# A change to a kernel

A Trainium2 kernel in Tile. Each change is traced through the code before it is run; then its result is given, and at the end why.

## The inputs

From the reference program:

~~~python
D_MODEL = 1024
BATCH = 1
SEQ = 512
DEPTH = 1
DEC_BATCH = 1
DEC_SEQ = 1024
PAST_LEN = 128
N_FOURIER_GROUPS = 4
FOURIER_GROUP_DIM = 128
FOURIER_WIDTH = N_FOURIER_GROUPS * FOURIER_GROUP_DIM
N_RET_HEADS = 8
RET_QK_DIM = 64
RET_V_DIM = 128
RET_QK_WIDTH = N_RET_HEADS * RET_QK_DIM
RET_V_WIDTH = N_RET_HEADS * RET_V_DIM
CHUNK = 128
ROPE_THETA = 10000.0
D_FF = 2816
CONV_WIDTH = 3
NORM_EPS = 1e-6
GN_EPS = 1e-5
IN_SPLITS = [FOURIER_WIDTH, RET_QK_WIDTH, RET_QK_WIDTH, RET_V_WIDTH, RET_V_WIDTH, D_MODEL, D_MODEL]
IN_WIDTH = sum(IN_SPLITS)
kernel_name = "hybrid_fnet_retention_convglu_encoder"
_drawn_inputs = setup_inputs
def setup_inputs(seed: int = 0) -> dict:
    key = jax.random.key(seed)
    ks = jax.random.split(key, 16)
    f32 = jnp.float32
    gamma0 = 1.0 - 2.0 ** (-5.0 - np.arange(N_RET_HEADS, dtype=np.float32))
    logit0 = jnp.asarray(np.log(gamma0 / (1.0 - gamma0)).astype(np.float32))
    decay_logit = logit0[None, None, :] + 0.05 * jax.random.normal(ks[7], (DEPTH, 2, N_RET_HEADS), f32)
    return {
        "x_prompt": jax.random.normal(ks[0], (BATCH, SEQ, D_MODEL), f32),
        "x_sample": jax.random.normal(ks[1], (DEC_BATCH, DEC_SEQ, D_MODEL), f32),
        "norm1_g": 1.0 + 0.02 * jax.random.normal(ks[2], (DEPTH, D_MODEL), f32),
        "w_in": jax.random.normal(ks[3], (DEPTH, D_MODEL, IN_WIDTH), f32) * D_MODEL ** -0.5,
        "w_four_proj": jax.random.normal(ks[4], (DEPTH, FOURIER_WIDTH, D_MODEL), f32) * FOURIER_WIDTH ** -0.5,
        "w_ret_proj": jax.random.normal(ks[5], (DEPTH, RET_V_WIDTH, D_MODEL), f32) * RET_V_WIDTH ** -0.5,
        "w_out": jax.random.normal(ks[6], (DEPTH, D_MODEL, D_MODEL), f32) * D_MODEL ** -0.5,
        "ret_decay_logit": decay_logit,
        "norm2_g": 1.0 + 0.02 * jax.random.normal(ks[8], (DEPTH, D_MODEL), f32),
        "w_up": jax.random.normal(ks[9], (DEPTH, D_MODEL, 2 * D_FF), f32) * D_MODEL ** -0.5,
        "conv_w": jax.random.normal(ks[10], (DEPTH, CONV_WIDTH, D_FF), f32) * CONV_WIDTH ** -0.5,
        "conv_b": 0.01 * jax.random.normal(ks[11], (DEPTH, D_FF), f32),
        "w_down": jax.random.normal(ks[12], (DEPTH, D_FF, D_MODEL), f32) * D_FF ** -0.5,
        "final_norm_g": 1.0 + 0.02 * jax.random.normal(ks[13], (D_MODEL,), f32),
    }
def setup_inputs(seed=0):
    import zlib
    import numpy as np
    out = dict(_drawn_inputs(seed))
    spreads = {}
    factors = {'norm1_g': 3.409, 'norm2_g': 4.077, 'conv_b': 23.395, 'final_norm_g': 7.509}
    for name, (base, spread) in spreads.items():
        noise = np.random.default_rng([zlib.crc32(name.encode()), seed]).standard_normal(out[name].shape)
        drawn = base * np.exp(spread * noise) if base else spread * noise
        out[name] = __import__('jax').numpy.asarray(drawn.astype(out[name].dtype))
    for name, factor in factors.items():
        out[name] = (out[name] * factor).astype(out[name].dtype)
    return out
~~~

## The kernel

This version passes the check below.

~~~python
from contextlib import ExitStack
import numpy as np
import concourse.bass as bass
from concourse import mybir
F32 = mybir.dt.float32
F32R = mybir.dt.float32r
AF = mybir.ActivationFunctionType
ALU = mybir.AluOpType
PSUM = bass.MemoryType.PSUM
DRAM = bass.MemoryType.DRAM
P = 128
KD = 8
TC = 512
FF = 22
HEADS = 8
EPS = 1e-6
GN_EPS = 1e-5
LOG2E = 1.4426950408889634
SEQS = ((0, 4, 0, 1), (4, 8, 1, 2))
SL_F, SL_GA, SL_GRET, SL_QKV, SL_GB = 0, 4, 12, 20, 36
SL_RP, SL_WO, SL_UP, SL_DN = 44, 52, 60, 104
N_SLABS = 126
C_ID, C_CS, C_POS, C_SEL, C_END = 0, 128, 256, 260, 388
R_A1, R_A2, R_COS, R_SIN, R_END = 0, 128, 256, 512, 1024
V_G1, V_G2, V_GF, V_CW, V_CB, V_DL, V_END = 0, 8, 16, 24, 90, 112, 128
def emit(ctx, tc, x, wsl, wfour, tab, cst, rcst, vec, out):
    nc = tc.nc
    const = ctx.enter_context(tc.tile_pool(name="const", bufs=1))
    dram = ctx.enter_context(tc.tile_pool(name="spill", bufs=1, space=DRAM))
    upool = ctx.enter_context(tc.tile_pool(name="u", bufs=24))
    psp = ctx.enter_context(tc.tile_pool(name="ps", bufs=8, space=PSUM))
    def bank(cols=512):
        t = psp.tile([P, 512], F32, name="bank", tag="bank")
        return t if cols == 512 else t[:, :cols]
    cs = const.tile([P, C_END], F32, name="cs")
    vc = const.tile([P, V_END], F32, name="vc")
    ones = const.tile([P, 1], F32, name="ones")
    nc.gpsimd.memset(ones, 1.0)
    mhalf = const.tile([P, 8], F32, name="mhalf")
    nc.gpsimd.memset(mhalf, -0.5)
    two = const.tile([P, 1], F32, name="two")
    nc.gpsimd.memset(two, 2.0)
    ident = cs[:, C_ID:C_ID + P]
    nc.sync.dma_start(vc, vec)
    def spill(name):
        return dram.tile([P, TC], F32, name=name, tag=name)
    ma_d = [[spill(f"ma{n}_{t}") for t in range(3)] for n in range(KD)]
    sb_d = [[spill(f"sb{n}_{t}") for t in range(3)] for n in range(KD)]
    og_d = [[spill(f"og{n}_{t}") for t in range(3)] for n in range(KD)]
    x2_d = [[spill(f"xx{n}_{t}") for t in range(3)] for n in range(KD)]
    def utile(kind, dtype=F32R):
        return upool.tile([P, TC], dtype, name=kind, tag=kind)
    def split(h, l, src):
        nc.scalar.copy(h, src)
        nc.vector.tensor_tensor(l, src, h.bitcast(F32), op=ALU.subtract)
    state = {}
    def tmp(name):
        pool, tag, bufs = state["tmp"]
        return pool.tile([P, TC], F32, name=name, tag=tag, bufs=bufs)
    def slab(src, cols=1024):
        pool = state["w"]
        r = pool.tile([P, 1032], F32, name="wr", tag="wr", bufs=2)
        l = pool.tile([P, 1032], F32R, name="wl", tag="wl", bufs=state["nw"])
        h = pool.tile([P, 1032], F32R, name="wh", tag="wh", bufs=state["nw"])
        nc.sync.dma_start(r[:, :cols], src)
        split(h[:, :cols], l[:, :cols], r[:, :cols])
        return h, l
    def wslab(i):
        return slab(wsl[i])
    def mm3(o, lh, ll, rh, rl, first, last):
        nc.tensor.matmul(o, lh, rh, start=first, stop=False)
        nc.tensor.matmul(o, ll, rh, start=False, stop=False)
        nc.tensor.matmul(o, lh, rl, start=False, stop=last)
    def proj_steps(ps, w, act):
        for k in range(KD):
            c = slice(k * P, (k + 1) * P)
            mm3(ps, w[0][:, c], w[1][:, c], act[0][k], act[1][k], k == 0, k == KD - 1)
            if k in (2, 5):
                yield
    def proj(w, act):
        ps = bank()
        for _ in proj_steps(ps, w, act):
            pass
        return ps
    def rstd_cols(acc):
        ps = bank(4)
        for c in range(4):
            nc.tensor.matmul(ps[:, c:c + 1], acc[:, c * P:(c + 1) * P], ones, start=True, stop=True)
        v = const.tile([P, 4], F32, name="nv", tag="nv", bufs=1)
        r = const.tile([P, 4], F32, name="nr", tag="nr", bufs=9)
        nc.vector.tensor_scalar(v, ps, 1.0 / 1024.0, EPS, op0=ALU.mult, op1=ALU.add)
        nc.gpsimd.tensor_tensor(r, v, mhalf[:, 0:4], op=ALU.pow)
        return r
    def rstd_rows(r):
        ps = bank()
        for c in range(4):
            nc.tensor.matmul(ps[:, c * P:(c + 1) * P], r[:, c:c + 1].broadcast_to([P, P]), ident,
                             start=True, stop=True)
        return ps
    class SumSq:
        def __init__(self, first=None):
            self.acc, self.first = None, first
        def add(self, src):
            sq = self.first if self.acc is None and self.first is not None else tmp("sq")
            nc.scalar.activation(sq, src, AF.Square)
            if self.acc is None:
                self.acc = sq
            else:
                nc.vector.tensor_tensor(self.acc, self.acc, sq, op=ALU.add)
    bctx = ExitStack()
    rc = bctx.enter_context(tc.tile_pool(name="rc", bufs=1, reuse_waits="tile"))
    state.update(w=bctx.enter_context(tc.tile_pool(name="wB", bufs=1, reuse_waits="tile")), nw=5)
    fctx = ExitStack()
    pqp = fctx.enter_context(tc.tile_pool(name="pq", bufs=1, side="right", reuse_waits="tile"))
    f1ctx = ExitStack()
    fp = f1ctx.enter_context(tc.tile_pool(name="f1", bufs=13, side="right", reuse_waits="tile"))
    state["tmp"] = fp, "f2", 13
    u = [None] * 3
    rcol, rrow = [None] * 3, [None] * 3
    class Prep:
        def __init__(self, t):
            self.t = t
            self.ss = SumSq(rc.tile([P, R_END], F32, name="rs", tag="rs")[:, :TC] if t == 0 else None)
            self.xs = []
            u[t] = ([], [])
        def load(self, k):
            xs = tmp("xs") if self.t == 2 else utile(("uh", "ul")[self.t], F32)
            nc.sync.dma_start(xs, x[self.t, k])
            g = vc[:, V_G1 + k:V_G1 + k + 1]
            h, l = utile("uh"), utile("ul")
            nc.scalar.activation(h, xs, AF.Identity, scale=g)
            nc.vector.scalar_tensor_tensor(l, xs, g, h.bitcast(F32), op0=ALU.mult, op1=ALU.subtract)
            u[self.t][0].append(h)
            u[self.t][1].append(l)
            self.xs.append(xs)
        def square(self):
            self.ss.add(self.xs.pop(0))
        def both(self):
            for k in range(KD):
                self.load(k)
                self.square()
        def cols(self):
            rcol[self.t] = rstd_cols(self.ss.acc)
        def rows(self):
            ps = rstd_rows(rcol[self.t])
            rrow[self.t] = rc.tile([P, TC], F32, name=f"rrow{self.t}")
            nc.scalar.copy(rrow[self.t], ps)
    def f_slab(pr, kk):
        return wslab(SL_F + 2 * pr + kk)
    def f_mm(ps, g, t, k):
        c = slice((k % 4) * 256 + g % 2 * P, (k % 4) * 256 + (g % 2 + 1) * P)
        w = wf[g // 2][k // 4]
        mm3(ps, w[0][:, c], w[1][:, c], u[t][0][k], u[t][1][k], k == 0, k == KD - 1)
    ft = {}
    def f_evac(t, g, ps):
        ft[t, g] = fp.tile([P, TC], F32, name="ft", tag="f2")
        nc.scalar.copy(ft[t, g], ps)
    def f_proj(t, g):
        ps = bank()
        for k in range(KD):
            f_mm(ps, g, t, k)
        f_evac(t, g, ps)
    pq = {}
    z64 = [[fp.tile([P, n, 4], F32R, name=f"z64{i}{n}", bufs=1) for i in range(2)] for _, n, _, _ in SEQS]
    def channel_dft(si, pr):
        c0, ncs, t0, nt = SEQS[si]
        zt = []
        for c2 in range(ncs // 2):
            ps = bank()
            zh = fp.tile([P, 512], F32R, name="zh", tag="f2")
            zl = fp.tile([P, 512], F32R, name="zl", tag="f2")
            for j in range(2):
                c = 2 * c2 + j
                b = slice(j * 256, (j + 1) * 256)
                o = ps[:, b].rearrange("p (q g j) -> p q g j", q=2, g=2)
                for gi in range(2):
                    src = ft[t0 + c // 4, 2 * pr + gi]
                    nc.tensor.matmul(o[:, :, gi], src[:, (c % 4) * P:(c % 4 + 1) * P],
                                     cs[:, C_CS:C_CS + P], start=True, stop=True)
                r = rcol[t0 + c // 4][:, c % 4:c % 4 + 1]
                nc.scalar.activation(zh[:, b], ps[:, b], AF.Identity, scale=r)
                nc.vector.scalar_tensor_tensor(zl[:, b], ps[:, b], r, zh.bitcast(F32)[:, b],
                                               op0=ALU.mult, op1=ALU.subtract)
            for z, zz in ((zh, z64[si][0]), (zl, z64[si][1])):
                nc.vector.tensor_copy(zz[:, 2 * c2:2 * c2 + 2, 2 * pr:2 * pr + 2],
                                      z.bitcast(F32).rearrange("p (c q x) -> p c q x", c=2, q=2)[:, :, 1, 0:128:64])
            zt.append((zh, zl))
        return zt
    def sequence_dft(si, zts):
        c0, ncs, t0, nt = SEQS[si]
        spans = nt
        acc = {pr: [[bank(258) for _ in range(spans)] for _ in range(2)] for pr in zts}
        acc64 = [bank(258) for _ in range(spans)] if 1 in zts else []
        per = 4 // (2 * spans)
        for c in range(ncs):
            if c % per == 0:
                th, tl = slab(tab[si * 2 + c // per], 1032)
            b = (c % 2) * 256
            for pr, zt in zts.items():
                zh, zl = zt[c // 2]
                for q in range(2):
                    for s in range(spans):
                        col = ((c % per) * 2 * spans + q * spans + s) * 258
                        m = slice(b + q * P, b + (q + 1) * P)
                        args = (th[:, col:col + 258], tl[:, col:col + 258], c == 0, c == ncs - 1)
                        mm3(acc[pr][q][s], zh[:, m], zl[:, m], *args)
                        if q == 0 and pr == 1:
                            mm3(acc64[s][0:4], z64[si][0][:, c], z64[si][1][:, c], *args)
        w = spans * 258
        for pr in zts:
            for q in range(2):
                h = pqp.tile([P, w], F32R, name=f"pq{si}{pr}{q}h")
                l = pqp.tile([P, w], F32R, name=f"pq{si}{pr}{q}l")
                for s in range(spans):
                    m = slice(s * 258, (s + 1) * 258)
                    split(h[:, m], l[:, m], acc[pr][q][s])
                pq[si, pr, q] = h, l
        if not acc64:
            return
        m64 = fp.tile([P, 516], F32, name="m64", tag="m64", bufs=1)
        n64 = pqp.tile([P, w], F32R, name=f"n64{si}")
        for s in range(spans):
            nc.scalar.copy(m64[0:4, s * 258:(s + 1) * 258], acc64[s][0:4])
        for s in range(spans):
            m = slice(s * 258, (s + 1) * 258)
            ps = bank(258)
            nc.tensor.matmul(ps, cs[0:4, C_SEL:C_SEL + P], m64[0:4, m], start=True, stop=True)
            nc.scalar.copy(n64[:, m], ps)
            nc.vector.tensor_tensor(n64[32:64, m], ps[32:64], n64.bitcast(F32)[32:64, m], op=ALU.subtract)
        pq[si, 64] = n64
    preps = [Prep(0)]
    preps[0].load(0)
    wf = [[f_slab(0, 0)], [f_slab(1, 0)]]
    for k in range(1, KD):
        preps[0].load(k)
    for pr in range(2):
        wf[pr].append(f_slab(pr, 1))
    for k in range(KD):
        preps[0].square()
    nc.sync.dma_start(cs, cst)
    fps = [bank() for _ in range(4)]
    for k in range(KD):
        for g in range(4):
            f_mm(fps[g], g, 0, k)
    preps[0].cols()
    for g in range(4):
        f_evac(0, g, fps[g])
    preps.append(Prep(1))
    preps[1].both()
    f_proj(1, 0)
    z00 = channel_dft(0, 0)
    f_proj(1, 1)
    z01 = channel_dft(0, 1)
    preps[1].cols()
    preps.append(Prep(2))
    preps[2].both()
    sequence_dft(0, {0: z00, 1: z01})
    f_proj(2, 0)
    f_proj(2, 1)
    preps[2].cols()
    rs = rc.tile([P, R_END], F32, name="rs", tag="rs")
    nc.sync.dma_start(rs, rcst)
    def small(name, cols=16):
        return rc.tile([P, cols], F32, name=name)
    dl = vc[:, V_DL:V_DL + 16]
    a = const.tile([P, 16], F32, name="nv", tag="nv", bufs=1)
    e, z, z2, pl, l2 = (small(n) for n in ("de", "dz", "dz2", "dp", "dl2"))
    nc.vector.scalar_tensor_tensor(a, dl, -1.0, dl, op0=ALU.mult, op1=ALU.max)
    nc.vector.tensor_scalar(a, a, -LOG2E, None, op0=ALU.mult)
    nc.gpsimd.tensor_tensor(e, two.broadcast_to([P, 16]), a, op=ALU.pow)
    nc.vector.tensor_scalar(z, e, 2.0, None, op0=ALU.add)
    nc.vector.reciprocal(z2, z)
    nc.vector.tensor_tensor(z, e, z2, op=ALU.mult)
    nc.vector.tensor_tensor(z2, z, z, op=ALU.mult)
    nc.vector.tensor_scalar(pl, z2, 2.0 / 19.0, None, op0=ALU.mult)
    for m in (17, 15, 13, 11, 9, 7, 5, 3):
        nc.vector.scalar_tensor_tensor(pl, pl, 2.0 / m, z2, op0=ALU.add, op1=ALU.mult)
    nc.vector.scalar_tensor_tensor(pl, pl, 2.0, z, op0=ALU.add, op1=ALU.mult)
    nc.vector.tensor_scalar(z, dl, 0.0, None, op0=ALU.min)
    nc.vector.tensor_tensor(z, z, pl, op=ALU.subtract)
    nc.vector.tensor_scalar(l2, z, LOG2E, None, op0=ALU.mult)
    ex = rc.tile([P, 2, 2, 8], F32, name="ex")
    for which in range(2):
        for d in range(2):
            col = C_POS + 2 * which + d
            nc.vector.tensor_scalar(ex[:, which, d], l2[:, 8 * d:8 * d + 8], cs[:, col:col + 1], None, op0=ALU.mult)
    qk_dec = rc.tile([P, 2, 2, 8], F32, name="qk_dec")
    nc.gpsimd.tensor_tensor(qk_dec.rearrange("p a b c -> p (a b c)"), two.broadcast_to([P, 32]),
                            ex.rearrange("p a b c -> p (a b c)"), op=ALU.pow)
    nc.vector.tensor_scalar(qk_dec[:, 0], qk_dec[:, 0], 0.125, None, op0=ALU.mult)
    gx = small("gx", 8)
    nc.vector.tensor_scalar(gx[0:64], l2[0:64, 0:8], 128.0, None, op0=ALU.mult)
    nc.vector.tensor_scalar(gx[64:128], l2[64:128, 8:16], 128.0, None, op0=ALU.mult)
    g128 = small("g128", 8)
    nc.gpsimd.tensor_tensor(g128, two.broadcast_to([P, 8]), gx, op=ALU.pow)
    decD, decT = {}, {}
    def decay_d(hp):
        D = rc.tile([P, 2, P], F32, name="D", tag="D", bufs=4)
        for i in range(2):
            h = 2 * hp + i
            nc.vector.tensor_scalar(D[:, i], rs[:, R_A1:R_A1 + P], l2[:, h:h + 1], None, op0=ALU.mult)
            nc.vector.scalar_tensor_tensor(D[:, i], rs[:, R_A2:R_A2 + P], l2[:, 8 + h:9 + h], D[:, i],
                                           op0=ALU.mult, op1=ALU.add)
        D = D.rearrange("p h n -> p (h n)")
        decD[hp] = D
        for q in range(4):
            m = slice(64 * q, 64 * (q + 1))
            nc.gpsimd.tensor_tensor(D[:, m], two.broadcast_to([P, 64]), D[:, m], op=ALU.pow)
    def decay_t(hp):
        TD = rc.tile([P, 2, P], F32, name="TD", tag="TD", bufs=2)
        ps = bank(256)
        for i in range(2):
            h = 2 * hp + i
            nc.vector.tensor_copy(TD[:, i].rearrange("p (d j) -> p d j", d=2),
                                  qk_dec[:, 0, :, h].unsqueeze(2).broadcast_to([P, 2, 64]))
            nc.tensor.transpose(ps[:, i * P:(i + 1) * P], TD[:, i], ident)
        decT[hp] = TD.rearrange("p h n -> p (h n)")
        nc.vector.tensor_copy(decT[hp], ps)
    for hp in range(4):
        decay_d(hp)
    z10 = channel_dft(1, 0)
    for g in (2, 3):
        for t in (1, 2):
            f_proj(t, g)
    sequence_dft(1, {0: z10})
    sequence_dft(1, {1: channel_dft(1, 1)})
    for q in preps:
        q.rows()
    f1ctx.close()
    def gate(pool, tag, ps, t):
        sg = pool.tile([P, TC], F32, name="sg", tag=tag)
        nc.vector.tensor_tensor(sg, ps, rrow[t], op=ALU.mult)
        nc.scalar.activation(sg, sg, AF.Sigmoid)
        return sg
    f2ctx = ExitStack()
    f2 = f2ctx.enter_context(tc.tile_pool(name="f2", bufs=2, side="right", reuse_waits="tile"))
    for n in range(KD):
        wp = state["w"]
        ra = wp.tile([P, 1032], F32, name="wr", tag="wr", bufs=2)
        rb = f2.tile([P, 512], F32, name="rb", tag="rb")
        wl = wp.tile([P, 1032], F32R, name="wl", tag="wl", bufs=state["nw"])
        wh = wp.tile([P, 1032], F32R, name="wh", tag="wh", bufs=state["nw"])
        nc.sync.dma_start(ra[:, :640], wfour[n, :, 0:640])
        nc.sync.dma_start(rb[:, :512], wfour[n, :, 640:1152])
        nc.vector.tensor_tensor(ra[:, 0:256], ra[:, 0:256], rb[:, 0:256], op=ALU.add)
        nc.vector.tensor_tensor(ra[:, 256:512], ra[:, 256:512], rb[:, 256:512], op=ALU.subtract)
        split(wh[:, :640], wl[:, :640], ra[:, :640])
        nc.vector.tensor_copy(wh[64:96, 512:640], wl[64:96, 512:640])
        br = f2.tile([P, 3 * TC], F32, name="br", tag="br")
        for si, (c0, ncs, t0, nt) in enumerate(SEQS):
            S = nt * TC
            b = br[:, t0 * TC:t0 * TC + S]
            for s in range(nt):
                m = slice(s * 258, (s + 1) * 258)
                pe, po = bank(258), bank(258)
                for q, ps in ((0, pe), (1, po)):
                    for pr in range(2):
                        c = slice((2 * q + pr) * P, (2 * q + pr + 1) * P)
                        h, l = pq[si, pr, q]
                        mm3(ps, wh[:, c], wl[:, c], h[:, m], l[:, m], pr == 0, q == 1 and pr == 1)
                    if q == 0:
                        nc.tensor.matmul(ps, wh[:, 512:640], pq[si, 64][:, m], start=False, stop=True)
                ob = f2.tile([P, 258], F32, name="ob", tag="ob")
                nc.scalar.copy(ob, po)
                lo = s * 258
                hi = min(lo + 258, S // 2 + 1)
                nc.vector.tensor_tensor(b[:, lo:hi], pe[:, :hi - lo], ob[:, :hi - lo], op=ALU.add)
                rl, rh = max(lo, 1), min(hi, S // 2)
                nc.vector.tensor_tensor(b[:, S - rl:S - rh:-1], pe[:, rl - lo:rh - lo], ob[:, rl - lo:rh - lo],
                                        op=ALU.subtract)
        wga = wslab(SL_GA + n)
        for t in range(3):
            sg = gate(f2, "sga", proj(wga, u[t]), t)
            nc.vector.tensor_tensor(sg, sg, br[:, t * TC:(t + 1) * TC], op=ALU.mult)
            nc.sync.dma_start(ma_d[n][t], sg)
    f2ctx.close()
    fctx.close()
    sides = []
    def drive(main):
        for _ in main:
            for sd in list(sides):
                if next(sd, sides) is sides:
                    sides.remove(sd)
    rctx = ExitStack()
    rp = rctx.enter_context(tc.tile_pool(name="ret", bufs=2, side="right", reuse_waits="tile"))
    qbds = []
    for i in range(2):
        qbd = rp.tile([P, 2, P], F32, name=f"qbd{i}", tag=f"qbd{i}", bufs=1)
        nc.gpsimd.memset(qbd, 0.0)
        qbds.append(qbd)
    turn = [0]
    class Seq:
        def __init__(self, hp, si):
            self.hp, self.si = hp, si
            self.S, self.qd, self.os = {}, {}, {}
            self.st = None
        def s_tile(self, c):
            if c not in self.S:
                self.S[c] = rp.tile([P, 256], F32, name="S", tag="S", bufs=8)
            return self.S[c]
    def ret_chunk(sq, c, ps):
        hp = sq.hp
        c0, ncs, t0, nt = SEQS[sq.si]
        S = sq.S
        pr = rp.tile([P, 512], F32, name="pr", tag="pr")
        nc.scalar.activation(pr, ps, AF.Identity, scale=rcol[t0 + c // 4][:, c % 4:c % 4 + 1])
        v = pr[:, 256:512]
        t1 = rp.tile([P, 4, 2, 32], F32, name="t1", tag="t1")
        t2 = rp.tile([P, 4, 2, 32], F32, name="t2", tag="t2", bufs=1)
        cos = rs[:, R_COS + 32 * c:R_COS + 32 * (c + 1)]
        sin = rs[:, R_SIN + 64 * c:R_SIN + 64 * (c + 1)].rearrange("p (s j) -> p s j", s=2)
        nc.vector.tensor_tensor(t1.rearrange("p a s j -> p (a s) j"),
                                pr[:, 0:256].rearrange("p (a j) -> p a j", j=32),
                                cos.unsqueeze(1).broadcast_to([P, 8, 32]), op=ALU.mult)
        nc.vector.tensor_tensor(t2, pr[:, 0:256].rearrange("p (a s j) -> p a s j", s=2, j=32)[:, :, ::-1, :],
                                sin.unsqueeze(1).broadcast_to([P, 4, 2, 32]), op=ALU.mult)
        r = rp.tile([P, 384], F32, name="r", tag="r")
        t1f, t2f = (q.rearrange("p a s j -> p a (s j)") for q in (t1, t2))
        nc.vector.tensor_tensor(r[:, 0:256].rearrange("p (h d j) -> p h d j", h=2, d=2),
                                t1f[:, 0:2].unsqueeze(2).broadcast_to([P, 2, 2, 64]),
                                t2f[:, 0:2].unsqueeze(2).broadcast_to([P, 2, 2, 64]), op=ALU.add)
        rk = r[:, 256:384].rearrange("p (h j) -> p h j", h=2)
        nc.vector.tensor_tensor(rk, t1f[:, 2:4], t2f[:, 2:4], op=ALU.add)
        kd = rp.tile([P, 2, 2, 64], F32, name="kd", tag="kd")
        nc.gpsimd.tensor_tensor(kd, rk.unsqueeze(2).broadcast_to([P, 2, 2, 64]),
                                qk_dec[:, 1, :, 2 * hp:2 * hp + 2].rearrange("p d h -> p h d")
                                .unsqueeze(3).broadcast_to([P, 2, 2, 64]), op=ALU.mult)
        yield
        yield
        tp = bank(384)
        for i in (2, 0, 1):
            nc.tensor.transpose(tp[:, i * P:(i + 1) * P], r[:, i * P:(i + 1) * P], ident)
        kT = rp.tile([P, P], F32, name="kT", tag="kT")
        nc.scalar.copy(kT, tp[:, 256:384])
        qbd = qbds[turn[0] % 2]
        turn[0] += 1
        nc.scalar.copy(qbd[0:64, 0], tp[0:64, 0:P])
        nc.vector.tensor_copy(qbd[64:128, 1], tp[64:128, P:2 * P])
        qd = sq.qd[c] = rp.tile([P, 256], F32, name="qd", tag="qd", bufs=9)
        nc.vector.tensor_tensor(qd, tp[:, 0:256], decT[hp], op=ALU.mult)
        yield
        sp = bank(256)
        nc.tensor.matmul(sp, kT, qbd.rearrange("p h n -> p (h n)"), start=True, stop=True)
        sT = rp.tile([P, 256], F32, name="sT", tag="sT")
        nc.vector.scalar_tensor_tensor(sT, sp, 0.125, decD[hp], op0=ALU.mult, op1=ALU.mult)
        yield
        kvp = bank()
        for i in range(2):
            m = slice(i * P, (i + 1) * P)
            nc.tensor.matmul(kvp[:, 256 + i * P:256 + (i + 1) * P], kd[:, i].rearrange("p d j -> p (d j)"),
                             v[:, m], start=True, stop=True)
        for i in range(2):
            m = slice(i * P, (i + 1) * P)
            nc.tensor.matmul(kvp[:, m], sT[:, m], v[:, m], start=True, stop=True)
        if c == 0:
            nc.gpsimd.memset(sq.s_tile(0)[0:64], 0.0)
        if c + 1 < ncs:
            nxt = sq.s_tile(c + 1)
            if c == 0:
                nc.scalar.copy(nxt[0:64], kvp[0:64, 256:512])
            else:
                for i in range(2):
                    m = slice(i * P, (i + 1) * P)
                    nc.vector.scalar_tensor_tensor(nxt[0:64, m], S[c][0:64, m],
                                                   g128[0:64, 2 * hp + i:2 * hp + i + 1],
                                                   kvp[0:64, 256 + i * P:256 + (i + 1) * P],
                                                   op0=ALU.mult, op1=ALU.add)
        else:
            nc.gpsimd.memset(S[c][64:128], 0.0)
        if c > 0:
            nc.scalar.copy(S[c - 1][64:128], kvp[64:128, 256:512])
        sq.os[c] = rp.tile([P, 256], F32, name="o", tag="o", bufs=12)
        nc.scalar.copy(sq.os[c], kvp[:, 0:256])
        if c == ncs - 1:
            sides.append(ret_states(sq))
    def ret_states(sq):
        hp = sq.hp
        c0, ncs, t0, nt = SEQS[sq.si]
        S, qd, os = sq.S, sq.qd, sq.os
        for c in range(ncs - 2, 0, -1):
            for i in range(2):
                m = slice(i * P, (i + 1) * P)
                nc.vector.scalar_tensor_tensor(S[c - 1][64:128, m], S[c][64:128, m],
                                               g128[64:128, 2 * hp + i:2 * hp + i + 1],
                                               S[c - 1][64:128, m], op0=ALU.mult, op1=ALU.add)
        yield
        for q in range(nt):
            st = rp.tile([P, 4, 2, 6], F32, name="st", tag="st")
            mv = rp.tile([P, 4, 2, 2], F32, name="mv", tag="mv")
            rr = rp.tile([P, 8], F32, name="rr", tag="rr")
            for j in range(3, -1, -1) if q == 0 and nt == 1 else range(4):
                c = 4 * q + j
                ps = bank(256)
                for i in range(2):
                    m = slice(i * P, (i + 1) * P)
                    nc.tensor.matmul(ps[:, m], qd[c][:, m], S[c][:, m], start=True, stop=True)
                nc.vector.tensor_tensor(os[c], ps, os[c], op=ALU.add)
                for i in range(2):
                    nc.vector.bn_stats(st[:, j, i], os[c][:, i * P:(i + 1) * P])
                    nc.vector.bn_aggr(mv[:, j, i], st[:, j, i])
                yield
            nc.vector.tensor_scalar(rr, mv.rearrange("p j i s -> p (j i) s")[:, :, 1], GN_EPS, None, op0=ALU.add)
            nc.gpsimd.tensor_tensor(rr, rr, mhalf, op=ALU.pow)
            yield
            yield
            for j in range(4):
                c = 4 * q + j
                for i in range(2):
                    m = slice(i * P, (i + 1) * P)
                    nc.vector.tensor_scalar(os[c][:, m], os[c][:, m], mv[:, j, i, 0:1],
                                            rr[:, 2 * j + i:2 * j + i + 1], op0=ALU.subtract, op1=ALU.mult)
            yield
    def ret_store(sq, q, i, sg):
        t = SEQS[sq.si][2] + q
        ps = bank()
        for j in range(4):
            nc.tensor.transpose(ps[:, j * P:(j + 1) * P], sq.os[4 * q + j][:, i * P:(i + 1) * P], ident)
        nc.vector.tensor_tensor(sg, ps, sg, op=ALU.mult)
        nc.sync.dma_start(og_d[2 * sq.hp + i][t], sg)
    def ret_stores(todo):
        for args in todo:
            ret_store(*args)
            yield
    def ret_main():
        for hp in range(4):
            wq = [wslab(SL_QKV + 4 * hp + i) for i in range(4)]
            seqs = []
            for si in range(2):
                c0, ncs, t0, nt = SEQS[si]
                sq = Seq(hp, si)
                seqs.append(sq)
                for c in range(ncs):
                    t = t0 + c // 4
                    tok = slice((c % 4) * P, (c % 4 + 1) * P)
                    ps = bank()
                    for k in range(KD):
                        col = slice((k % 2) * 512, (k % 2 + 1) * 512)
                        wh, wl = (w[:, col] for w in wq[k // 2])
                        mm3(ps, u[t][0][k][:, tok], u[t][1][k][:, tok], wh, wl, k == 0, k == KD - 1)
                        if k in (2, 5):
                            yield
                    sides.append(ret_chunk(sq, c, ps))
                    yield
            wg = [wslab(SL_GRET + 2 * hp + i) for i in range(2)]
            todo = []
            for t in range(3):
                for i in range(2):
                    ps = bank()
                    for _ in proj_steps(ps, wg[i], u[t]):
                        yield
                    g = rp.tile([P, TC], F32, name="g", tag="g")
                    sg = rp.tile([P, TC], F32, name="sg", tag="sg", bufs=4)
                    nc.vector.tensor_tensor(g, ps, rrow[t], op=ALU.mult)
                    nc.scalar.activation(sg, g, AF.Sigmoid)
                    nc.gpsimd.tensor_tensor(sg, g, sg, op=ALU.mult)
                    todo.append((seqs[0], 0, i, sg) if t == 0 else (seqs[1], t - 1, i, sg))
                    yield
                if t == 0 and hp < 3:
                    decay_t(hp + 1)
                if t == 0:
                    sides.append(ret_stores(todo))
                    todo = []
            sides.append(ret_stores(todo))
    def gb_main(ns, pool, tag):
        for n in ns:
            wgb = wslab(SL_GB + n)
            for t in range(3):
                ps = bank()
                for _ in proj_steps(ps, wgb, u[t]):
                    yield
                sg = gate(pool, tag, ps, t)
                nc.sync.dma_start(sb_d[n][t], sg)
                yield
    decay_t(0)
    drive(ret_main())
    drive(gb_main(range(5), rp, "g"))
    while sides:
        drive([0])
    rctx.close()
    cctx = ExitStack()
    cp = cctx.enter_context(tc.tile_pool(name="mrg", bufs=5, side="right", reuse_waits="tile"))
    def og_split(t):
        gh, gl = [], []
        for k in range(KD):
            o = cp.tile([P, TC], F32, name="og", tag="st")
            l = cp.tile([P, TC], F32R, name="gl", tag="gl", bufs=KD)
            h = cp.tile([P, TC], F32R, name="gh", tag="gh", bufs=KD)
            nc.sync.dma_start(o, og_d[k][t])
            split(h, l, o)
            gh.append(h)
            gl.append(l)
        return gh, gl
    drive(gb_main(range(5, 6), cp, "st"))
    og = og_split(0)
    drive(gb_main(range(6, 8), cp, "st"))
    bctx.close()
    state.update(w=ctx.enter_context(tc.tile_pool(name="wC", bufs=1, reuse_waits="tile")), nw=4)
    state["tmp"] = state["w"], "nt", 4
    mp = cctx.enter_context(tc.tile_pool(name="mh", bufs=KD, side="right", reuse_waits="tile"))
    u2 = [None] * 3
    def norm2(t, xs, ss):
        r = rstd_cols(ss.acc)
        yield
        ps = rstd_rows(r)
        u2[t] = ([], [])
        for k in range(KD):
            s = tmp("xn")
            nc.vector.scalar_tensor_tensor(s, xs[k], vc[:, V_G2 + k:V_G2 + k + 1], ps, op0=ALU.mult, op1=ALU.mult)
            xs[k] = None
            h, l = utile("uh"), utile("ul")
            u2[t][0].append(h)
            u2[t][1].append(l)
            split(h, l, s)
    pend = None
    for t in range(3):
        mh, ml = [], []
        for n in range(KD):
            w = wslab(SL_RP + n)
            ps = proj(w, og)
            l = mp.tile([P, TC], F32R, name="ml", tag="ml")
            h = mp.tile([P, TC], F32R, name="mh", tag="mh")
            sb = cp.tile([P, TC], F32, name="sb", tag="st")
            ma = cp.tile([P, TC], F32, name="ma", tag="st")
            nc.sync.dma_start(sb, sb_d[n][t])
            nc.sync.dma_start(ma, ma_d[n][t])
            nc.vector.tensor_tensor(sb, ps, sb, op=ALU.mult)
            nc.gpsimd.tensor_tensor(sb, sb, ma, op=ALU.add)
            split(h, l, sb)
            mh.append(h)
            ml.append(l)
            if pend:
                if next(pend, 0) == 0:
                    pend = None
        if t < 2:
            og = og_split(t + 1)
        ss = SumSq()
        xs = []
        for n in range(KD):
            w = wslab(SL_WO + n)
            ps = proj(w, (mh, ml))
            xr = utile("uh", F32)
            nc.sync.dma_start(xr, x[t, n])
            nc.vector.tensor_tensor(xr, ps, xr, op=ALU.add)
            nc.sync.dma_start(x2_d[n][t], xr)
            ss.add(xr)
            xs.append(xr)
        pend = norm2(t, xs, ss)
    groups = ((0,), (1, 2))
    ys = {}
    pool = {}
    def up(gi, j):
        dp = pool["d"]
        ts = groups[gi]
        n = len(ts) * TC
        w = wslab(SL_UP + 2 * j)
        hc = dp.tile([P, 2 * TC], F32, name="hc", tag="hc", bufs=2)
        cw = [vc[:, V_CW + 3 * j + i:V_CW + 3 * j + i + 1] for i in range(3)]
        hps = []
        for i, t in enumerate(ts):
            ps = proj(w, u2[t])
            nc.scalar.activation(hc[:, i * TC:(i + 1) * TC], ps, AF.Identity,
                                 bias=vc[:, V_CB + j:V_CB + j + 1], scale=cw[1])
            hps.append(ps)
        for i, ps in enumerate(hps):
            o = i * TC
            e = min(o + TC + 1, n)
            s = hc[:, o + 1:e]
            nc.vector.scalar_tensor_tensor(s, ps[:, :e - o - 1], cw[0], s, op0=ALU.mult, op1=ALU.add)
            b = max(o - 1, 0)
            s = hc[:, b:o + TC - 1]
            nc.vector.scalar_tensor_tensor(s, ps[:, b + 1 - o:TC], cw[2], s, op0=ALU.mult, op1=ALU.add)
        nc.scalar.activation(hc[:, :n], hc[:, :n], AF.Gelu)
        w = wslab(SL_UP + 2 * j + 1)
        al = dp.tile([P, 2 * TC], F32R, name="al", tag="al", bufs=3)
        ah = dp.tile([P, 2 * TC], F32R, name="ah", tag="ah", bufs=3)
        for i, t in enumerate(ts):
            ps = proj(w, u2[t])
            m = slice(i * TC, (i + 1) * TC)
            nc.vector.tensor_tensor(hc[:, m], ps, hc[:, m], op=ALU.mult)
        split(ah[:, :n], al[:, :n], hc[:, :n])
        return ah, al
    def final(t, ss):
        r = rstd_cols(ss.acc)
        yield
        ps = rstd_rows(r)
        rr = pool["d"].tile([P, 2 * TC], F32, name="hc", tag="hc", bufs=2)[:, :TC]
        nc.scalar.copy(rr, ps)
        for n in range(KD):
            y = ys[t, n]
            if t < 2 or n > 4:
                nc.gpsimd.tensor_tensor(y, y, rr, op=ALU.mult)
            else:
                nc.vector.tensor_tensor(y, y, ps, op=ALU.mult)
            nc.sync.dma_start(out[t, n], y)
    late = []
    def tick():
        for it in list(late):
            if next(it, late) is late:
                late.remove(it)
    def down(gi, b, acts):
        dp = pool["d"]
        ts = groups[gi]
        ws = [wslab(SL_DN + 2 * b + i) for i in range(2)]
        last = b == FF // 2 - 1
        for i, t in enumerate(ts):
            m = slice(i * TC, (i + 1) * TC)
            ss = SumSq()
            for n in range(KD):
                c = slice(n * P, (n + 1) * P)
                ps = bank()
                for q in range(2):
                    mm3(ps, ws[q][0][:, c], ws[q][1][:, c], acts[q][0][:, m], acts[q][1][:, m], q == 0, q == 1)
                if b == 0:
                    y = dp.tile([P, TC], F32, name="y", tag="y", bufs=16)
                    ys[t, n] = y
                    x2 = tmp("x2")
                    nc.sync.dma_start(x2, x2_d[n][t])
                    nc.vector.tensor_tensor(y, ps, x2, op=ALU.add)
                else:
                    y = ys[t, n]
                    nc.vector.tensor_tensor(y, ps, y, op=ALU.add)
                if last:
                    ss.add(y)
                    nc.scalar.activation(y, y, AF.Identity, scale=vc[:, V_GF + n:V_GF + n + 1])
                if n % 2:
                    tick()
            if last:
                late.append(final(t, ss))
    todo = None
    for gi in range(2):
        for b in range(FF // 2):
            if gi == 0 and b == 0:
                late.append(pend)
                w0 = None
                cctx.close()
                pool["d"] = ctx.enter_context(tc.tile_pool(name="ffn", bufs=5, side="right", reuse_waits="tile"))
            acts = [up(gi, 2 * b)]
            tick()
            if todo:
                down(*todo)
            acts.append(up(gi, 2 * b + 1))
            todo = (gi, b, acts)
    down(*todo)
    while late:
        tick()
def _layout(inputs):
    f = lambda a: np.ascontiguousarray(a, dtype=np.float32)
    xs = np.concatenate([np.asarray(inputs["x_prompt"])[0], np.asarray(inputs["x_sample"])[0]], axis=0)
    x = f(xs.reshape(3, TC, KD, P).transpose(0, 2, 3, 1))
    def cols(w, n):
        return w[:, n * P:(n + 1) * P].reshape(KD, P, P).transpose(1, 0, 2).reshape(P, 1024)
    w_in = np.asarray(inputs["w_in"])[0]
    w_up = np.asarray(inputs["w_up"])[0]
    w_dn = np.asarray(inputs["w_down"])[0]
    w_rp = np.asarray(inputs["w_ret_proj"])[0]
    w_o = np.asarray(inputs["w_out"])[0]
    w_f = np.asarray(inputs["w_four_proj"])[0]
    sl = []
    for pr in range(2):
        sl += list(w_in[:, pr * 256:(pr + 1) * 256].reshape(2, 4, P, 256).transpose(0, 2, 1, 3).reshape(2, P, 1024))
    sl += [cols(w_in[:, 3584:4608], n) for n in range(8)]
    sl += [cols(w_in[:, 2560:3584], n) for n in range(8)]
    for hp in range(4):
        g = np.concatenate([w_in[:, 512 + hp * 128:512 + (hp + 1) * 128],
                            w_in[:, 1024 + hp * 128:1024 + (hp + 1) * 128],
                            w_in[:, 1536 + hp * 256:1536 + (hp + 1) * 256]], axis=1)
        g = g.reshape(4, 2, P, 512).transpose(0, 2, 1, 3).reshape(4, P, 1024)
        sl += list(g)
    sl += [cols(w_in[:, 4608:5632], n) for n in range(8)]
    sl += [cols(w_rp, n) for n in range(8)]
    sl += [cols(w_o, n) for n in range(8)]
    for j in range(FF):
        sl += [cols(w_up, j), cols(w_up, FF + j)]
    sl += [w_dn[j * P:(j + 1) * P] for j in range(FF)]
    wsl = f(np.stack(sl))
    w3 = w_f.reshape(4, 128, 1024)
    z = np.zeros((1, 1024), np.float32)
    rows = np.zeros((P, 1152 // P, 1024), np.float32)
    for pr in range(2):
        for gi in range(2):
            w = w3[2 * pr + gi]
            m = slice(gi * 64, gi * 64 + 64)
            up_, dn_ = w[0:64], np.concatenate([z, w[127:64:-1]])
            rows[m, pr] = up_
            rows[m, 5 + pr] = dn_
            rows[m, 2 + pr] = dn_
            rows[m, 7 + pr] = np.concatenate([z, w[1:64]])
    for g in range(4):
        for r in (0, 32, 64):
            rows[r + g, 4] = w3[g, 64]
    wfour = f(rows.reshape(P, 9, KD, P).transpose(2, 0, 1, 3).reshape(KD, P, 1152))
    tab = []
    for S, spans in ((512, 1), (1024, 2)):
        s = np.arange(spans * 258, dtype=np.int64)
        t = np.arange(S, dtype=np.int64)
        ang = 2.0 * np.pi * ((t[:, None] * s[None, :]) % S) / S
        both = np.concatenate([np.cos(ang), np.sin(ang)], axis=1) / np.sqrt(S * 128.0)
        per = 2 // spans
        both = both.reshape(S // (P * per), per, P, spans * 516).transpose(0, 2, 1, 3)
        tab.append(both.reshape(-1, P, 1032))
    tab = f(np.concatenate(tab))
    cst = np.zeros((P, C_END), np.float32)
    cst[:, C_ID:C_ID + P] = np.eye(P)
    i = np.arange(P)
    ang = 2.0 * np.pi * ((i[:, None] * i[None, :]) % P) / P
    cst[:, C_CS:C_CS + 65] = np.cos(ang[:, 0:65])
    cst[:, C_CS + 65:C_CS + P] = np.sin(ang[:, 1:64])
    cst[:, C_POS:C_POS + 4] = np.stack([i + 1, 128 - i, 127 - i, i], axis=1)
    for g in range(4):
        for r in (0, 32, 64):
            cst[g, C_SEL + r + g] = 1.0
    rcst = np.zeros((P, R_END), np.float32)
    d = i[None, :] - i[:, None]
    rcst[:, R_A1:R_A1 + P] = np.maximum(d, 0)
    rcst[:, R_A2:R_A2 + P] = np.maximum(-d, 0)
    inv = (10000.0 ** (-np.arange(0, 64, 2, dtype=np.float32) / np.float32(64))).astype(np.float32)
    ang = (np.arange(1024, dtype=np.float32)[:, None] * inv[None, :]).astype(np.float32).astype(np.float64)
    ang = ang.reshape(8, P, 32).transpose(1, 0, 2)
    rcst[:, R_COS:R_COS + 256] = np.cos(ang).reshape(P, 256)
    rcst[:, R_SIN:R_SIN + 512] = np.stack([-np.sin(ang), np.sin(ang)], axis=2).reshape(P, 512)
    vec = np.zeros((P, V_END), np.float32)
    vec[:, V_G1:V_G1 + 8] = np.asarray(inputs["norm1_g"])[0].reshape(8, P).T
    vec[:, V_G2:V_G2 + 8] = np.asarray(inputs["norm2_g"])[0].reshape(8, P).T
    vec[:, V_GF:V_GF + 8] = np.asarray(inputs["final_norm_g"]).reshape(8, P).T
    vec[:, V_CW:V_CW + 66] = np.asarray(inputs["conv_w"])[0].reshape(3, FF, P).transpose(2, 1, 0).reshape(P, 66)
    vec[:, V_CB:V_CB + FF] = np.asarray(inputs["conv_b"])[0].reshape(FF, P).T
    vec[:, V_DL:V_DL + 16] = np.asarray(inputs["ret_decay_logit"])[0].reshape(1, 16)
    return [("x", x), ("wsl", wsl), ("wfour", wfour), ("tab", tab), ("cst", f(cst)), ("rcst", f(rcst)),
            ("vec", f(vec))]
def kernel(**inputs):
    import concourse.bacc as _bacc
    import concourse.tile as _tile
    from concourse.bass_utils import run_bass_kernel_spmd as _run
    arrays = _layout(inputs)
    nc = _bacc.Bacc("TRN2", target_bir_lowering=False, num_devices=1, dynamic_dma_scratch_size=1024)
    args = [nc.dram_tensor(n, a.shape, F32, kind="ExternalInput").ap() for n, a in arrays]
    out = nc.dram_tensor("out", (3, KD, P, TC), F32, kind="ExternalOutput").ap()
    with _tile.TileContext(nc) as tc, ExitStack() as ctx:
        emit(ctx, tc, *args, out)
    r = _run(nc, [dict(arrays)], core_ids=[0])
    y = np.asarray(r.results[0]["out"]).transpose(0, 3, 1, 2).reshape(3 * TC, 1024)
    return np.ascontiguousarray(y[None, :TC]), np.ascontiguousarray(y[None, TC:])
~~~

## The check

Each version is built for the chip and then run in the instruction-level simulator with its race detector on. The run must end, and the outputs must be finite and agree with the reference within bounds. A version can fail by a data race, a semaphore race, a deadlock, NaN or inf, wrong values, a read of memory that it has not written, or a refusal by the build. The simulator fills memory that was never written with NaN and refuses most reads of bytes that still belong to an earlier tile. Tile gives a tile its slot at its first write; tiles of one tag take their slots in the order in which the code first writes them, while other ready work may be reordered; a deadlock over slots is found when the kernel is built. The race detector takes semaphore waits and drains, with what follows from them, as order. Queue order serves between TensorE's matmuls and transposes, except in the row-tile case below; on another engine it does not order a compute instruction's write after an earlier compute instruction's read, whatever the distance. It also counts as data races, when nothing orders them, two engines on one PSUM bank and 32-partition quadrant, reads included; two matmuls from different row tiles of one tiling mode into one bank and quadrant; and two Pool instructions in which different Q7 cores both read or both write the same 16 partitions, the cores being counted from each operand's start partition. A wait on an engine's compute instruction covers its earlier compute instructions. Most reads of SBUF or PSUM bytes last written under another tensor's name are refused, padding included.

## Change 1, to the kernel above

~~~diff
--- before.py
+++ after.py
@@ -123,22 +123,26 @@
             self.ss = SumSq(rc.tile([P, R_END], F32, name="rs", tag="rs")[:, :TC] if t == 0 else None)
             self.xs = []
             u[t] = ([], [])
-        def load(self, k):
+        def fetch(self):
             xs = tmp("xs") if self.t == 2 else utile(("uh", "ul")[self.t], F32)
-            nc.sync.dma_start(xs, x[self.t, k])
+            nc.scalar.dma_start(xs, x[self.t, len(self.xs)])
+            self.xs.append(xs)
+        def scale(self):
+            k = len(u[self.t][0])
+            xs = self.xs[k]
             g = vc[:, V_G1 + k:V_G1 + k + 1]
             h, l = utile("uh"), utile("ul")
             nc.scalar.activation(h, xs, AF.Identity, scale=g)
             nc.vector.scalar_tensor_tensor(l, xs, g, h.bitcast(F32), op0=ALU.mult, op1=ALU.subtract)
             u[self.t][0].append(h)
             u[self.t][1].append(l)
-            self.xs.append(xs)
-        def square(self):
-            self.ss.add(self.xs.pop(0))
+        def square(self, k):
+            self.ss.add(self.xs[k])
+            self.xs[k] = None
         def both(self):
             for k in range(KD):
-                self.load(k)
-                self.square()
+                self.scale()
+                self.square(k)
         def cols(self):
             rcol[self.t] = rstd_cols(self.ss.acc)
         def rows(self):
@@ -206,6 +210,7 @@
                         mm3(acc[pr][q][s], zh[:, m], zl[:, m], *args)
                         if q == 0 and pr == 1:
                             mm3(acc64[s][0:4], z64[si][0][:, c], z64[si][1][:, c], *args)
+            yield
         w = spans * 258
         for pr in zts:
             for q in range(2):
@@ -228,16 +233,35 @@
             nc.scalar.copy(n64[:, m], ps)
             nc.vector.tensor_tensor(n64[32:64, m], ps[32:64], n64.bitcast(F32)[32:64, m], op=ALU.subtract)
         pq[si, 64] = n64
-    preps = [Prep(0)]
-    preps[0].load(0)
+    def gate(pool, tag, ps, t, bufs=None):
+        sg = pool.tile([P, TC], F32, name="sg", tag=tag, bufs=bufs)
+        nc.vector.tensor_tensor(sg, ps, rrow[t], op=ALU.mult)
+        nc.scalar.activation(sg, sg, AF.Sigmoid)
+        return sg
+    def gb_main(ns, pool, tag, bufs=None):
+        for n in ns:
+            wgb = wslab(SL_GB + n)
+            for t in range(3):
+                ps = bank()
+                for _ in proj_steps(ps, wgb, u[t]):
+                    yield
+                sg = gate(pool, tag, ps, t, bufs)
+                nc.sync.dma_start(sb_d[n][t], sg)
+                yield
+    preps = [Prep(t) for t in range(3)]
+    preps[0].fetch()
     wf = [[f_slab(0, 0)], [f_slab(1, 0)]]
     for k in range(1, KD):
-        preps[0].load(k)
+        preps[0].fetch()
     for pr in range(2):
         wf[pr].append(f_slab(pr, 1))
+    nc.sync.dma_start(cs, cst)
     for k in range(KD):
-        preps[0].square()
-    nc.sync.dma_start(cs, cst)
+        preps[1].fetch()
+    for k in range(KD):
+        preps[0].scale()
+    for k in range(KD):
+        preps[0].square(k)
     fps = [bank() for _ in range(4)]
     for k in range(KD):
         for g in range(4):
@@ -245,16 +269,16 @@
     preps[0].cols()
     for g in range(4):
         f_evac(0, g, fps[g])
-    preps.append(Prep(1))
     preps[1].both()
+    for k in range(KD):
+        preps[2].fetch()
     f_proj(1, 0)
     z00 = channel_dft(0, 0)
     f_proj(1, 1)
     z01 = channel_dft(0, 1)
     preps[1].cols()
-    preps.append(Prep(2))
     preps[2].both()
-    sequence_dft(0, {0: z00, 1: z01})
+    list(sequence_dft(0, {0: z00, 1: z01}))
     f_proj(2, 0)
     f_proj(2, 1)
     preps[2].cols()
@@ -319,19 +343,19 @@
     for hp in range(4):
         decay_d(hp)
     z10 = channel_dft(1, 0)
-    for g in (2, 3):
-        for t in (1, 2):
-            f_proj(t, g)
-    sequence_dft(1, {0: z10})
-    sequence_dft(1, {1: channel_dft(1, 1)})
+    todo = [(t, g) for g in (2, 3) for t in (1, 2)]
+    for i, _ in enumerate(sequence_dft(1, {0: z10})):
+        if i % 2 == 0 and todo:
+            f_proj(*todo.pop(0))
     for q in preps:
         q.rows()
+    z11 = channel_dft(1, 1)
+    fill = gb_main(range(1), fp, "f2", 13)
+    next(fill)
+    for _ in sequence_dft(1, {1: z11}):
+        next(fill, None)
+    list(fill)
     f1ctx.close()
-    def gate(pool, tag, ps, t):
-        sg = pool.tile([P, TC], F32, name="sg", tag=tag)
-        nc.vector.tensor_tensor(sg, ps, rrow[t], op=ALU.mult)
-        nc.scalar.activation(sg, sg, AF.Sigmoid)
-        return sg
     f2ctx = ExitStack()
     f2 = f2ctx.enter_context(tc.tile_pool(name="f2", bufs=2, side="right", reuse_waits="tile"))
     for n in range(KD):
@@ -561,19 +585,9 @@
                     sides.append(ret_stores(todo))
                     todo = []
             sides.append(ret_stores(todo))
-    def gb_main(ns, pool, tag):
-        for n in ns:
-            wgb = wslab(SL_GB + n)
-            for t in range(3):
-                ps = bank()
-                for _ in proj_steps(ps, wgb, u[t]):
-                    yield
-                sg = gate(pool, tag, ps, t)
-                nc.sync.dma_start(sb_d[n][t], sg)
-                yield
     decay_t(0)
     drive(ret_main())
-    drive(gb_main(range(5), rp, "g"))
+    drive(gb_main(range(1, 5), rp, "g"))
     while sides:
         drive([0])
     rctx.close()
~~~

### Trace

1. The hunks, in order.
   - `Prep`: `load` becomes `fetch` (DMA issued from `nc.scalar`, `xs` tile) and `scale` (`h`, `l`). `square(k)` indexes `self.xs`. Tags `uh`, `ul`, `f2`.
   - `sequence_dft`: a `yield` after each `c`, so it becomes a generator.
   - `gate` and `gb_main` move up and take `bufs`.
   - Opening: all three `Prep` objects are built first; `cs` loads earlier; the x fetches of t=1 precede `preps[0].scale()`.
   - The eight `preps[2].fetch()` calls come before `f_proj(1, 0)`; `list(sequence_dft(0, ...))`.
   - Sequence 1: `f_proj` calls between steps, rows earlier, `gb_main(range(1), fp, "f2", 13)` as filler.
   - The later call becomes `gb_main(range(1, 5), rp, "g")`.

2. `fetch` and `scale`. `nc.scalar.dma_start(xs, x[self.t, len(self.xs)])` runs with len 0..7, since the append follows and `square` sets None without shrinking the list. `k = len(u[self.t][0])` is 0, 1, ..., 7. Each `scale` reads a tile that its own `fetch` wrote. The Trainium skill (DMA page) puts plain loads on SP or ACT, so the engine is legal. Closed.

3. Tags `uh` and `ul`, 24 slots each. `uh`: 8 xs of t=0, 8 h of t=0, 8 h of t=1 = 24. `ul`: 8 xs of t=1, 8 l of t=0, 8 l of t=1 = 24. The h and l of t=2 take the slots of the squared xs tiles. Those squares stand earlier in the code. Closed.

4. Generators. Does every call still run its tail? `list(...)` exhausts sequence 0. The two `for` loops exhaust both sequence 1 calls, so the `pqp` splits are traced. `todo` has 4 entries and is popped at i = 0, 2, 4, 6, all before `channel_dft(1, 1)` reads `ft[.., 2..3]`. Closed.

5. Tag `f2`, 13 slots, in order of first write. `preps[0].square` uses 7 `sq` tiles, each freed by its add (the first square goes to `rs`). `f_evac` writes ft(0,0..3): 4 live. `preps[1].both()` leaves its first `sq` as accumulator, live until `preps[1].cols()`: 5 live. Next, `preps[2].fetch()` takes `tmp("xs") if self.t == 2`, and `state["tmp"] = fp, "f2", 13`. Eight more tiles: 13 live. All slots are full before `f_proj(1, 0)` writes its `ft`.

6. Who frees the eight xs? Their last reader is `preps[2].square(k)`. It writes `sq = tmp("sq")`, again tag `f2`, whose first write stands after those of ft(1,0), z00, ft(1,1) and z01. First writes in a tag keep code order, so no such square can run until all of those tiles have slots. Until then the eight xs pin 8 slots and 5 remain.

7. Can ft(1,0) and z00 get slots if other work moves ahead? The `channel_dft(0, 0)` matmuls write only banks and free ft(0,0), ft(0,1). The `channel_dft(0, 1)` matmuls can likewise run early and free ft(0,2), ft(0,3). The `cols` matmuls free the accumulator. Banks then held: two for z00, one for `f_proj(1, 1)`, two for z01, within 8. So 5 slots come free, and ft(1,0) plus the four tiles `zh, zl, zh, zl` of z00 fill them exactly: 8 + 1 + 4 = 13. ft(1,0) stays until `channel_dft(1, 0)`. ft(1,1), next in order, has no slot.

8. Can z00 be consumed before z01 exists? In program order no: `for pr, zt in zts.items()` follows pr 0 with pr 1 at c=0, and pr 1 reads z01. With generous reordering, the pr 0 matmuls of c=0 and c=1 could run first. They need slab 0 of `tab`. Tag `wh` and tag `wl` have `nw=5`: four are held by `wf` and the fifth takes slab 0. z00's first pair is then freed: 2 slots.

9. Continue from there. ft(1,1) takes one slot and `zh` of z01's first pair the other. Live: 8 xs, ft(1,0), ft(1,1), z00's second pair (2), one `zh` = 13. The matching `zl` has no slot.
   - z00's second pair is read at c=2, 3, which need slab 1 (`if c % per == 0`, per = 2). Slab 1 needs a sixth `wh`/`wl` slot. Slab 0 is freed only after the pr 1 matmuls of c=0, 1, which read the missing `zl`.
   - Could `wf` be freed instead? `wf[0]` is read by `f_proj(2, 0)` and `f_proj(2, 1)`. Their banks are first written after `acc[1]` and `acc64`, which wait for z01. `wf[1]` is needed later still.
   - ft(1,0) and ft(1,1) are freed by `channel_dft(1, 0)`, whose banks are also later in order.

   So even the most permissive order closes a cycle: `zl` of z01 waits for a slot, the slot for a later reader, and that reader for this `zl`.

10. Did the old placement fit? Before the change, the xs and sq of t=2 were written after z01: ft(1,0), ft(1,1), eight z tiles, one accumulator, one xs and one sq make 13. The old order used all 13 slots with one xs at a time. The new order asks for 8 + 2 + 8 = 18 before the first square. This agrees with the constant 13.

11. Remaining places. `gate(..., bufs=None)` only hands a default on. `rrow` is set by `rows()` before the filler uses it. Slab n=0 of `SL_GB` is done once by the filler and 1..4 later, so `sb_d[0]` is written. No tracing error that would come before scheduling appears in the Python.

12. Weighing. The shortage in tag `f2` comes from code order and slot counts, so it does not depend on timing. It is met early in the kernel, and a slot cycle is found when the kernel is built, before any value or race can be examined. Nothing else found competes with it. Forecast: a deadlock over the `f2` slots, with `preps[2].fetch()` holding eight of the thirteen until squares that are ordered behind z01.

Verdict before the run: it deadlocks (chance of passing: 3 in 100).

### Result

The version deadlocked.

~~~text
DeadlockException: Deadlock detected!
Tile wh_700 (needed by I-702, InstTensorCopy from kernel.py::54) is waiting for a slot of tag 'wh' (without tag= or offset=, a tile's tag is its name) of pool 'wB' (bufs=5); all of that tag's slots are held by wh_192, wh_198, wh_218, wh_224, wh_664.
Tile wr_998 (needed by I-1001, InstDMACopy from kernel.py::65) is waiting for a slot of tag 'wr' (without tag= or offset=, a tile's tag is its name) of pool 'wB' (bufs=2); all of that tag's slots are held by wr_698, wr_953.
Tile zh_515 (needed by I-519, InstActivation from kernel.py::185) is waiting for a slot of tag 'f2' of pool 'f1' (bufs=13); all of that tag's slots are held by ft_408, ft_410, ft_412, ft_414, ft_512, xs_471, xs_473, xs_475, xs_477, xs_479, xs_481, xs_483, xs_485.
Tile uh_8632 (needed by I-8633, InstDMACopy from kernel.py::656) is waiting for a slot of tag 'uh' (without tag= or offset=, a tile's tag is its name) of pool 'u' (bufs=24); all of that tag's slots are held by uh_245, uh_249, uh_253, uh_257, uh_261, uh_265, uh_269, uh_273, uh_416, uh_422, uh_429, uh_436, uh_443, uh_450, uh_457, uh_464, uh_602, uh_608, uh_615, uh_622, uh_629, uh_636, uh_643, uh_650.
If the tiles on a line above must be live at the same time, raise bufs= for their tag or give some of them another tag.
  line 852, in kernel: with _tile.TileContext(nc) as tc, ExitStack() as ctx:
~~~

## Trying a fix

Steps 5 and 6 found it: `zh_515` waits for `f2` while eight `xs` and five `ft` tiles hold all 13 slots. A repair must order squares between fetches: beside ten `ft` and z tiles, three slots remain for `xs`, accumulator and `sq`, so one `xs` may come early.

~~~diff
--- before.py
+++ after.py
@@ -271,6 +271,5 @@
         f_evac(0, g, fps[g])
     preps[1].both()
-    for k in range(KD):
-        preps[2].fetch()
+    preps[2].fetch()
     f_proj(1, 0)
     z00 = channel_dft(0, 0)
@@ -278,5 +277,9 @@
     z01 = channel_dft(0, 1)
     preps[1].cols()
-    preps[2].both()
+    for k in range(KD):
+        if k:
+            preps[2].fetch()
+        preps[2].scale()
+        preps[2].square(k)
     list(sequence_dft(0, {0: z00, 1: z01}))
     f_proj(2, 0)
~~~

Before the first square of t=2, `f2` holds at most two `ft`, eight z tiles, the t=1 accumulator and one `xs`: 12 of 13. Its `sq` makes 13; each later `xs` or `sq` follows a release. The filler in sequence 1 is the new risk: banks come to 6 + 1, the `wh` slots to one `wgb` plus four, and `f2` has 8 z tiles beside its `sg`. These fit, so a pass is likely. Chance of passing: 86 in 100.

The patched version passed the check.

The run confirms that the slot cycle is gone and no further fault shows in the check; the patched version was not run on a chip. The patch cures the fault and gives up the early fetch of seven of the eight t=2 tiles. "A repair must order squares between fetches" is too strong: another tag with room for these `xs` would also serve. The count "12 of 13" leaves out ft(0,2) and ft(0,3): if the bank pins them as described below, the last `zl` of z01 brings the demand to four `ft`, eight z tiles, the accumulator and one `xs`, 14 in all. It fits in 13 because `preps[1].cols()` needs no `f2` slot and can free the accumulator first.

## Why change 1 failed

Tiles of one tag get slots in code order of first write, by the check's stated rule. Before the change, each t=2 `xs` was loaded and squared in turn, after z01.

The t=0 `ft` tiles are likely pinned by the bank: in `channel_dft` the j=1 matmuls write the bank that the j=0 activation into `zh` reads, and Tile keeps a same-bank pair of two engines in order.

On a chip. The build stops while the instructions are being ordered, so no program exists and nothing reaches a chip.

The trace in hindsight. Step 6 decided it: eight `xs` pin `f2` slots until a square that is ordered behind z01.

Step 7 is false: "The `channel_dft(0, 0)` matmuls write only banks and free ft(0,0), ft(0,1)", the same for pr 1, and "So 5 slots come free". The message still lists all four t=0 `ft`; one slot came free, likely the accumulator's, and ft(1,0) took it.

Steps 8 and 9 build on that. Step 9's "The matching `zl` has no slot" is false as the point of the stop: it came at the first `zh`, before any z00 tile had a slot. Its sixth `wh` slot agrees with the message.

Step 10's 13 and 18 recount correctly. The failing version never ran, so its result settles the slot doubt only. The patched version's pass speaks for the lines that the two share, the generators and the filler among them, as far as the check looks.

To carry over. When loads are moved ahead of other first writes of the same tag, add the prefetched tiles to those already live, and where the slots do not suffice, check that their last reader waits, through a slot or otherwise, for none of the tiles they starve. In such a count, a matmul that writes a bank which an earlier instruction of another engine has yet to read holds its inputs until that read.
